# A change to a kernel

A Trainium2 kernel in raw Bass. Each change is traced through the code before it is run; then its result is given, and at the end why.

## The inputs

From the reference program:

~~~python
D_MODEL = 2048
BATCH = 1
SEQ = 512
DEPTH = 1
DEC_BATCH = 8
DEC_SEQ = 1
PAST_LEN = 2048
PAGE_SIZE = 128
HEAD_DIM = 128
N_HEADS = D_MODEL // HEAD_DIM
N_KV_HEADS = 4
KV_GROUP = N_HEADS // N_KV_HEADS
ATT_WIDTH = N_HEADS * HEAD_DIM
KV_WIDTH = N_KV_HEADS * HEAD_DIM
IDX_HEADS = 16
IDX_DIM = 128
IDX_SCALE = (IDX_HEADS * IDX_DIM) ** -0.5
TOPK_MAX = 256
Q_BLOCK = 128
POOL_WINDOWS = (2, 4, 8, 16)
POOL_GROUPS = 4
POOL_WIDTH = D_MODEL // 2
POOL_GROUP_DIM = POOL_WIDTH // POOL_GROUPS
POOL_STATE = max(POOL_WINDOWS) - 1
ROPE_THETA = 10000.0
EPS = 1e-6
IN_SIZES = (ATT_WIDTH, KV_WIDTH, KV_WIDTH, IDX_HEADS * IDX_DIM, IDX_DIM, IDX_HEADS,
            ATT_WIDTH, POOL_WIDTH, POOL_WIDTH, D_MODEL, D_MODEL)
IN_WIDTH = sum(IN_SIZES)
kernel_name = 'dsa_pool_gated_hybrid_step'
_drawn_inputs = setup_inputs
def setup_inputs(seed: int = 0) -> dict:
    key = jax.random.key(seed)
    ks = jax.random.split(key, 20)
    f = jnp.float32
    n_pages = PAST_LEN // PAGE_SIZE
    n_used = DEC_BATCH * n_pages
    n_pool = n_used + max(n_used // 4, 1)
    def nrm(k, shape, s):
        return jax.random.normal(k, shape, f) * s
    page_table = jax.random.permutation(ks[8], n_pool)[:n_used].reshape(DEC_BATCH, n_pages).astype(jnp.int32)
    return {
        'x_prompt': nrm(ks[0], (BATCH, SEQ, D_MODEL), 1.0),
        'x_sample': nrm(ks[1], (DEC_BATCH, DEC_SEQ, D_MODEL), 1.0),
        'c_prompt': nrm(ks[2], (BATCH, D_MODEL), 1.0),
        'c_sample': nrm(ks[3], (DEC_BATCH, D_MODEL), 1.0),
        'cache_k': nrm(ks[4], (DEPTH, n_pool, PAGE_SIZE, N_KV_HEADS, HEAD_DIM), 1.0),
        'cache_v': nrm(ks[5], (DEPTH, n_pool, PAGE_SIZE, N_KV_HEADS, HEAD_DIM), 1.0),
        'cache_kidx': nrm(ks[6], (DEPTH, n_pool, PAGE_SIZE, IDX_DIM), 1.0),
        'state_pool': nrm(ks[7], (DEPTH, DEC_BATCH, POOL_STATE, POOL_WIDTH), 1.0),
        'page_table': page_table,
        'g_norm': 1.0 + nrm(ks[9], (DEPTH, D_MODEL), 0.01),
        'w_ada': nrm(ks[10], (DEPTH, D_MODEL, 3 * D_MODEL), 0.5 * D_MODEL ** -0.5),
        'b_ada': nrm(ks[11], (DEPTH, 3 * D_MODEL), 0.01),
        'w_in': nrm(ks[12], (DEPTH, D_MODEL, IN_WIDTH), D_MODEL ** -0.5),
        'w_pool': nrm(ks[13], (DEPTH, POOL_GROUPS, POOL_GROUP_DIM, POOL_GROUP_DIM), POOL_GROUP_DIM ** -0.5),
        's_pool': 1.0 + nrm(ks[14], (DEPTH, POOL_WIDTH), 0.1),
        'w_a_proj': nrm(ks[15], (DEPTH, ATT_WIDTH, D_MODEL), ATT_WIDTH ** -0.5),
        'w_b_proj': nrm(ks[16], (DEPTH, POOL_WIDTH, D_MODEL), POOL_WIDTH ** -0.5),
        'w_out': nrm(ks[17], (DEPTH, D_MODEL, D_MODEL), D_MODEL ** -0.5),
        'g_final': 1.0 + nrm(ks[18], (D_MODEL,), 0.01),
    }
def setup_inputs(seed=0):
    import zlib
    import numpy as np
    out = dict(_drawn_inputs(seed))
    spreads = {}
    factors = {'g_norm': 5.916, 'b_ada': 4.969, 'g_final': 5.658}
    for name, (base, spread) in spreads.items():
        noise = np.random.default_rng([zlib.crc32(name.encode()), seed]).standard_normal(out[name].shape)
        drawn = base * np.exp(spread * noise) if base else spread * noise
        out[name] = __import__('jax').numpy.asarray(drawn.astype(out[name].dtype))
    for name, factor in factors.items():
        out[name] = (out[name] * factor).astype(out[name].dtype)
    return out
~~~

## The kernel

This version passes the check below. Parts that the changes do not touch are left out, as marked.

~~~python
from contextlib import ExitStack
import numpy as np
import concourse.bass as bass
import concourse.mybir as mybir
F32 = mybir.dt.float32
F32R = mybir.dt.float32r
BF16 = mybir.dt.bfloat16
U32 = mybir.dt.uint32
I32 = mybir.dt.int32
ALU = mybir.AluOpType
ACT = mybir.ActivationFunctionType
AX = mybir.AxisListType
P = 128
D = 2048
KT = D // P
SEQ = 512
NB = 8
TOK = SEQ + NB
HALF = TOK // 2
QT = TOK - P
HEADS = 16
KVH = 4
PAST = 2048
PAGES = PAST // P
TOPK_P = 128
TOPK_S = 256
# ... lines 27 to 35 left out
C_GA, C_U, C_GB, C_MA, C_MB = 5264, 7312, 8336, 9360, 11408
CHUNKS = 4 * NB
ADA_CHUNKS = [4, 5, 6, 7, 0, 1, 2, 3]
# ... lines 39 to 44 left out
RING_SEM = [RING_AT[u] % STAGES for u in range(ADA_UNITS)]
RING_USE = [RING_SEM[:u].count(RING_SEM[u]) for u in range(ADA_UNITS)]
# ... lines 47 to 58 stand in the diff
GATED = 8
S_AT = [(0, 0), (1, 0), (0, 128), (2, 0)]
PT_AT = {(qb, kb): sum(4 - k for k in range(kb)) + qb - kb for kb in range(4) for qb in range(kb, 4)}
class Chain:
# ... lines 63 to 67 left out
    def step(self, ins):
        self.count(ins)
        self.eng.wait_ge(self.sem, self.at + self.k)
# ... lines 71 to 75 left out
    def leave(self, times):
        assert self.k == self.per, (self.k, self.per)
# ... lines 78 to 80 left out
def build(nc, t, out):
# ... lines 82 to 88 left out
    def at(name, off, shape, dt=F32):
        size = int(np.prod(shape[1:])) * (2 if dt == BF16 else 4)
        assert off + size <= 229368 - BASE, (name, off, size)
# ... lines 92 to 102 left out
    sgaS = at("sgaS", A0 + 5376, [P, HEADS, NB])
    attS = at("attS", A0 + 5888, [P, HEADS, NB])
    A1 = A0 + 6400
    xs = at("xs", A1, [NB, D])
    scoreS = at("scoreS", A1, [NB, PAST + 8])
    ys = at("ys", A1, [NB, D])
    A2 = A1 + 8256
    TAIL = A2 + 78336
# ... lines 111 to 181 left out
    big1 = at("big1", A2, [P, KT, TOK])
# ... lines 183 to 193 left out
    Z = A2 + 66560
# ... lines 195 to 199 left out
    idxS = at("idxS", TAIL + 1664, [NB, TOPK_S], U32)
    idx8 = at("idx8", TAIL + 2688, [NB, 8], U32)
    rowT = at("rowT", TAIL + 2752, [P, 2, NB], U32)
    ptf = at("ptf", TAIL + 2816, [NB, PAGES])
    pti = at("pti", TAIL + 2880, [NB, PAGES], I32)
    ksel = [at("ksel0", Z + 5216, [P, 2, 512]), at("ksel1", A2 + 12 * 2080, [P, 2, 512])]
    vsel = [at("vsel0", Z + 9312, [P, 2, 512]), at("vsel1", A2 + 14 * 2080, [P, 2, 512])]
    rowf = at("rowf", A1, [NB, 6, 256])
# ... lines 208 to 253 left out
    banks = [ps[:, j, 0:HALF] for j in range(3)] + [acc[p][:, j, 0:HALF] for p in (1, 0) for j in range(2)]
    banks.append(ps[:, 3, 0:HALF])
# ... lines 256 to 262 stand in the diff
    lo_ready = [sem(f"lo_ready{p}") for p in range(2)]
    unit_done = [sem(f"unit_done{p}") for p in range(2)]
    acc_free = [sem(f"acc_free{p}") for p in range(2)]
    S = sem
    bulk_landed = [sem(f"bulk_landed{i}") for i in range(4)]
    gate_stored = [sem(f"gate{i}_stored") for i in range(2)]
    TOKENS_LANDED = 16
    GATES_LANDED = 16 * (PAIRS + 2)
    def block_landed(i):
        return TOKENS_LANDED + 16 * (i + 1)
    ksel_new, ksel_landed = ([sem(f"ksel_{n}{p}") for p in range(2)] for n in ("new", "landed"))
    vsel_new, vsel_landed = ([sem(f"vsel_{n}{p}") for p in range(2)] for n in ("new", "landed"))
# ... lines 275 to 277 left out
    def quarter(w, kq, c):
        return w[kq * 512:(kq + 1) * 512, bass.ds(c, 512)].rearrange("(k p) n -> p k n", p=P)
# ... lines 280 to 294 stand in the diff
    @block.sync
    def _(sp):
# ... lines 297 to 308 left out
        def load_early(e, first=False):
            load(*early_at(e), cols(w_in, C_MB + P * e), first=first)
# ... lines 311 to 316 left out
        for i in range(4):
            sp.dma_start(x_tok[:, i, :], t["x_prompt"][0, i * P:(i + 1) * P, :]).then_inc(bulk_landed[i], 16)
# ... lines 319 to 341 left out
        def load_block(i, feature_half, k_half, freed, count):
            sp.wait_ge(freed, count)
            sp.dma_start(block_of(feature_half, k_half).rearrange("p (k n) -> p k n", n=P),
                         block_cols(i, feature_half, k_half)).then_inc(bulk_landed[2 * feature_half + k_half], 16)
# ... lines 346 to 354 left out
        sp.wait_ge(S("block_lo"), OPS - 1)
        load(Q_A, 1, cols(w_in, C_KI))
        sp.wait_ge(S("block_lo"), OPS)
        load(Q_A + 1, 0, cols(w_in, C_QI))
        sp.wait_ge(S("block_used"), OPS)
# ... lines 360 to 370 left out
        for h in range(2):
            load(Q_C + h, 0, cols(w_in, C_Q + P * h))
            load(Q_C + h, 1, cols(w_in, C_GA + P * h))
# ... lines 374 to 377 left out
        sp.dma_start(out["k_s"], stok[:, 0, :]).then_inc(S("out_front"), 16)
        sp.dma_start(out["v_s"], stok[:, 1, :]).then_inc(S("out_front"), 16)
        with sp.Fori(2, HEADS) as h:
            load(Q_C + h, 0, cols(w_in, C_Q + P * h))
            load(Q_C + h, 1, cols(w_in, C_GA + P * h))
        load(Q_D, 0, cols(w_in, C_U))
        load(Q_D, 1, cols(w_in, C_U + P))
        load(Q_D + 1, 0, cols(w_in, C_GB))
        load(Q_D + 1, 1, cols(w_in, C_GB + P))
# ... lines 387 to 391 left out
        for g in range(4):
            if g:
                load(Q_D + 2 * g + 1, 0, cols(w_in, C_GB + 256 * g))
                load(Q_D + 2 * g + 1, 1, cols(w_in, C_GB + 256 * g + P))
            if g < 3:
                load(Q_D + 2 * g + 2, 0, cols(w_in, C_U + 256 * g + 256))
                load(Q_D + 2 * g + 2, 1, cols(w_in, C_U + 256 * g + 256 + P))
            else:
                load(Q_E, 0, cols(w_b, P * B_ORDER[0]))
                load(Q_E, 1, cols(w_b, P * B_ORDER[1]))
# ... lines 402 to 404 left out
        sp.dma_start(pti[:], t["page_table"]).then_inc(S("pt_landed"), 16)
        sp.wait_ge(S("mix_mm"), 8)
        for x in range(2):
            sp.wait_ge(gate_stored[x], 16 * (PAIRS + PLAIN // 2))
        for g in (1, 2, 3, 0):
            if g == 3:
                sp.wait_ge(S("out_pool"), 16 * 9)
            sp.dma_start(big2[:, 4 * g:4 * g + 4, :], mb_dram[4 * g:4 * g + 4].rearrange("e p n -> p e n")
                         ).then_inc(bulk_landed[g], 16)
            if g == 1:
                load(Q_E + 1, 0, cols(w_b, P * B_ORDER[2]))
                load(Q_E + 1, 1, cols(w_b, P * B_ORDER[3]))
        for n in range(4, KT):
            load(Q_E + n // 2, n % 2, cols(w_b, P * B_ORDER[n]))
            i = (n - 4) // 2
            if n % 2 == 0 and i < 4:
# ... lines 421 to 423 left out
                    sp.wait_ge(S("corr_mm"), i)
                sp.dma_start(corr_unit[:].rearrange("p (k n) -> p k n", n=512), quarter(w_in, i, C_MB)
# ... lines 426 to 432 stand in the diff
        load(Q_F2, 1, cols(w_a, P))
        sp.wait_ge(S("sa_oT"), NB)
        for k in range(KT):
# ... lines 436 to 441 stand in the diff
            sp.dma_start(gate_row[:], t["b_ada"][0:1, 2 * D + 512 * c:2 * D + 512 * (c + 1)].broadcast_to([NB + 1, 512])
                         ).then_inc(S("gate_bias_landed"), 16)
# ... lines 444 to 448 left out
        for n in range(2, 2 * 8):
            load(Q_F2 + n // 2, n % 2, cols(w_a, P * n))
# ... lines 451 to 453 left out
            c, part = divmod(n - 4, 3)
            if n >= 4 and part < 2:
                load_gate_unit(4 * c + 2 * part)
                load_gate_unit(4 * c + 2 * part + 1)
            if n >= 7 and part == 0:
# ... lines 459 to 461 left out
        for kq in range(2):
            load(Q_G, kq, quarter(w_out, kq, 0))
# ... lines 464 to 467 left out
        for kq in range(2, 4):
            sp.wait_ge(S("sample_used"), kq - 1)
            load(Q_G + 1, kq - 2, quarter(w_out, kq, 0))
# ... lines 471 to 479 left out
        for c in range(1, 4):
            for kq in range(4):
                sp.wait_ge(S("sample_used"), 4 * c + kq - 1)
                load(Q_G + 2 * c + kq // 2, kq % 2, quarter(w_out, kq, 512 * c))
# ... lines 484 to 493 left out
    def _(pool):
# ... lines 495 to 520 left out
        for j in range(1, 8):
            for u in range(4 * j - 1, 4 * j + 3):
                gather(u)
            lo(Q_B + (j + 2) // 2, j % 2)
# ... lines 525 to 549 left out
        lo(Q_C + 1, 0)
        pool.wait_ge(S("out_front"), 6 * 16)
        head_parts(0)
        with pool.Fori(1, HEADS - 1) as h:
            lo(Q_C + h, 1)
            lo(Q_C + h + 1, 0)
            head_parts(h)
        lo(Q_C + HEADS - 1, 1)
        lo(Q_C + HEADS, 0)
        head_parts(HEADS - 1, last=True)
        lo(Q_D, 1)
        with pool.Fori(Q_D + 1, Q_E) as q:
            lo(q, 0)
            lo(q, 1)
        with pool.Fori(Q_E, Q_F1) as q:
            lo(q, 0, n=1024)
            lo(q, 1, n=1024)
        lo(Q_F1, 0)
        lo(Q_F1, 1)
# ... lines 569 to 574 left out
                    bounds_check=rows.shape[0] - 1, oob_is_err=False).then_inc(landed[b % 2], 16)
        def select_keys(b):
# ... lines 577 to 590 stand in the diff
        with pool.Fori(Q_G, Q_END) as q:
            lo(q, 0)
            lo(q, 1)
    @block.scalar
    def _(act):
# ... lines 596 to 613 left out
        def squares(i):
            n, x = (P, x_tok[:, i, :]) if i < 4 else (NB, xs[:])
            act.wait_ge(bulk_landed[i] if i < 4 else S("xs_landed"), 16)
# ... lines 617 to 632 left out
        def act_high(g, shifted=False):
            if shifted and g < 3:
                act.wait_ge(S("act_spent"), g + 1)
# ... lines 636 to 640 left out
        def early_out(e):
# ... lines 642 to 647 left out
            act.dma_start(mb_dram[e], xstage[p][:]).then_inc(gate_stored[p], 16)
# ... lines 649 to 679 left out
        def block_high(n):
            i, o = divmod(n, 7)
            if o == A11:
                act.wait_ge(bulk_landed[0], block_landed(i))
            elif o == A12:
                act.wait_ge(bulk_landed[1], block_landed(i))
            elif o == A22:
                act.wait_ge(bulk_landed[3], block_landed(i))
# ... lines 688 to 694 stand in the diff
                act.wait_ge(unit_done[0], 4)
            nc.scalar.copy(op_hi[slot(n)][:], SOURCE[o]).then_inc(S("block_hi"), 1)
        def plain_gate(e):
# ... lines 698 to 701 left out
            act.dma_start(mb_dram[e], gate_out[p][:]).then_inc(gate_stored[p], 16)
        def pair_gate(i, x):
            act.wait_ge(S("block_comb"), COMBS * i + (6 if x else 7))
# ... lines 705 to 707 left out
            act.dma_start(mb_dram[PLAIN + 2 * i + x], gate_out[x][:]).then_inc(gate_stored[x], 16)
        def copy_first(i):
            act.wait_ge(S("block_used"), 7 * i + A11 + 1)
            if i:
                act.wait_ge(S("block_comb"), COMBS * (i - 1) + 2)
            nc.scalar.copy(held[0][:], banks[7 * i % 8]).then_inc(S("block_copy"), 1)
        act.wait_ge(unit_done[0], Q_A)
# ... lines 715 to 727 left out
        for n in range(OPS):
# ... lines 729 to 731 left out
            if n + 4 < OPS:
                block_high(n + 4)
            elif n == OPS - 2:
                act.wait_ge(S("block_used"), OPS - 1)
                hi(Q_A, 1)
            elif n == OPS - 1:
                act.wait_ge(S("block_used"), OPS)
                hi(Q_A + 1, 0)
# ... lines 740 to 743 left out
        pair_gate(PAIRS - 1, 0)
# ... lines 745 to 819 left out
        with act.Fori(1, HEADS) as h:
# ... lines 821 to 825 left out
        for g in range(4):
            q = Q_D + 2 * g
# ... lines 828 to 841 left out
        for n in range(2, KT):
            hi(Q_E + n // 2, n % 2, n=1024)
# ... lines 844 to 850 left out
        hi(Q_F1, 0)
        hi(Q_F1, 1)
        act.wait_ge(acc_free[0], N_F1)
        act.wait_ge(acc_free[1], N_F1)
        def att_high(k):
            act.wait_ge(stage_landed[k % STAGES], 16 * (STAGE_ADA[k % STAGES] + k // STAGES + 1))
            nc.scalar.copy(act_hi[:, k, 0:SEQ], att_stage[k % STAGES][:])
            nc.scalar.copy(act_hi[:, k, SEQ:TOK], attS[:, k, :]).then_inc(S("att_hi_ready"), 1)
# ... lines 859 to 875 stand in the diff
                    att_high(k)
            if n:
# ... lines 878 to 891 stand in the diff
            hi(q + 1, 0)
            hi(q + 1, 1)
        hi(Q_G, 0)
        for k in range(KT):
            if k < 12:
                act.wait_ge(S("act_spent"), 6 + k // 4 + 1)
            elif k == 12:
                hi(Q_G, 1)
            act.wait_ge(S("m_ready"), k + 1)
            nc.scalar.activation(act_hi[:, k, :], big2[:, k, :], ACT.Copy, scale=0.5).then_inc(S("m_hi_ready"), 1)
        def out_squares(c, first=False, final=False):
            for q in (Q_G + 2 * c, Q_G + 2 * c + 1):
                if not (final and q == Q_END - 1):
# ... lines 905 to 928 left out
        with act.Fori(1, 3) as c:
# ... lines 930 to 932 left out
    def _(dve):
        v = nc.vector
        chain = Chain(dve, sem("dve_chain"))
        step = chain.step
        def inverse_root(n, c, count):
            var, root, tmp = ss[0:n, c], rstd[0:n, c], newton[0:n, c]
            dve.wait_ge(S("root_ready"), count)
            step(v.tensor_scalar(var, var, 1.0 / D, EPS, ALU.mult, ALU.add))
# ... lines 941 to 943 left out
            step(v.tensor_scalar(tmp, tmp, -0.5, 1.5, ALU.mult, ALU.add))
# ... lines 945 to 983 left out
        pg = pgf[:].rearrange("p n b -> p (n b)")
        step(v.scalar_tensor_tensor(pg, pg, 32.0, lane.broadcast_to([P, 4 * NB]), ALU.mult, ALU.add))
        v.tensor_copy(pgr[:], pg).then_inc(S("front_set"), 1)
# ... lines 987 to 1057 left out
        def block_sum(i, o):
            if o == S1:
                dve.wait_ge(bulk_landed[2], block_landed(i))
                dve.wait_ge(bulk_landed[3], block_landed(i))
# ... lines 1062 to 1065 left out
            elif o == S3:
                dve.wait_ge(bulk_landed[0], block_landed(i))
# ... lines 1068 to 1078 left out
        def plus(i, o, src, dst):
            dve.wait_ge(S("block_used"), 7 * i + o + 1)
            v.tensor_tensor(dst, banks[(7 * i + o) % 8], src[:], ALU.add).then_inc(S("block_comb"), 1)
        def made(i, n):
            dve.wait_ge(S("block_comb"), COMBS * i + n)
        def combine(i, o):
# ... lines 1085 to 1090 left out
            if o == A12:
                dve.wait_ge(gate_stored[0], 16 * (i + PLAIN // 2))
                plus(i, A12, held[0], c0[:, first])
            if o == S3:
# ... lines 1095 to 1098 left out
                dve.wait_ge(gate_stored[1], 16 * (i + PLAIN // 2))
# ... lines 1100 to 1106 left out
        dve.wait_ge(unit_done[0], Q_A)
# ... lines 1108 to 1140 left out
        dve.wait_ge(S("block_used"), OPS)
# ... lines 1142 to 1159 left out
        def index_query(i, p, first=False):
# ... lines 1161 to 1164 left out
            dst, part = qiT[p][:, P:TOK], swp[:, P:TOK]
            dve.wait_ge(unit_done[p], Q_A + 1 + i + 1)
            v.tensor_tensor(dst, src, cosT[:, P:TOK], ALU.mult)
            v.tensor_tensor(part[0:64], src[64:128], sinT[64:128, P:TOK], ALU.mult)
            v.tensor_tensor(part[64:128], src[0:64], sinT[0:64, P:TOK], ALU.mult).then_inc(acc_free[p], 1)
            dve.wait_ge(acc_free[p], N_A + 1 + i + 1)
# ... lines 1171 to 1209 left out
        dve.wait_ge(gate_stored[0], 16 * (PAIRS + PLAIN // 2))
        dve.wait_ge(gate_stored[1], 16 * (PAIRS + PLAIN // 2))
# ... lines 1212 to 1253 left out
        def body_c(h, first=False):
# ... lines 1255 to 1286 left out
            dve.wait_ge(acc_free[1], N_C + h + 1)
            v.tensor_scalar(sgaS[:, h, :], silu_ga[:, h % GATED, SEQ:TOK], 0.5, None, ALU.mult).then_inc(S("sga_ready"), 1)
# ... lines 1289 to 1306 left out
        def late_round(r):
            a = scoreS[:, 0:PAST + 1]
            step(v.max(max8[0:NB], a))
            step(v.max_index(idx8[:], max8[0:NB], a))
            chain.count(v.tensor_copy(idxS[:, 8 * r + 128:8 * r + 136], idx8[:]))
            step(v.match_replace(a, max8[0:NB], a, TAKEN))
        dve.wait_ge(S("attn_evac"), HEADS + 1)
        step(v.tensor_scalar(spT, spT, 0.5, None, ALU.mult))
        for g, w in enumerate(WINDOWS):
            for p in range(2):
                j = 2 * g + p
                dve.wait_ge(unit_done[p], Q_D + 2 * g + 1)
# ... lines 1319 to 1329 left out
                while s < w:
                    step(v.tensor_tensor(win[n % 2][:, 2 * s - 1:], src[:, 2 * s - 1:], src[:, s - 1:16 + SEQ - s],
                                         ALU.add))
# ... lines 1333 to 1340 left out
                step(v.tensor_reduce(wsum8[:], ext[p][:, :, 16 - w:16], AX.X, ALU.add))
# ... lines 1342 to 1348 left out
            for p in range(2):
# ... lines 1350 to 1353 left out
                v.scalar_tensor_tensor(halves(e_back[:]), halves(e_back[:]), 1.0, accv[p], ALU.add, ALU.mult
                                       ).then_inc(acc_free[p], 1)
                dve.wait_ge(acc_free[p], N_D + 2 * g + 2)
                dve.wait_ge(S("mix_mm"), j + 1)
                v.scalar_tensor_tensor(halves(s_back[:]), ps[:, 2:4, 0:HALF], spT[:, j:j + 1], halves(e_back[:]),
                                       ALU.mult, ALU.mult).then_inc(S("pg_ready"), 1)
                dve.wait_ge(S("pool_hi_ready"), j + 1)
# ... lines 1361 to 1371 stand in the diff
                dve.wait_ge(S("corr_mm"), 4)
                v.tensor_copy(corr_rows[:], ps[:, 0, :]).then_inc(S("early_step"), 1)
            if n == 11:
                dve.wait_ge(S("corr_mm"), 5)
                dve.wait_ge(bulk_landed[0], GATES_LANDED)
                v.tensor_scalar(early_bias, early_cols[:, :, 0], 0.5, None, ALU.mult)
                v.tensor_tensor(big2[:, 0:EARLY, SEQ:TOK], big2[:, 0:EARLY, SEQ:TOK], early_cols[:, :, 1:9], ALU.add
                                ).then_inc(S("early_step"), 1)
            if j % 4 == 0 and j:
                dve.wait_ge(bulk_landed[j // 4], GATES_LANDED)
            if j == 0:
                dve.wait_ge(S("egb_ready"), 9)
# ... lines 1384 to 1446 stand in the diff
        step(v.memset(gate_wide[:], 0.0))
        v.tensor_copy(gate_wide[:, :, 0:NB + 1], cT).then_inc(S("gate_wide_ready"), 1)
# ... lines 1449 to 1452 left out
        for j in range(KT):
            i, p = j // 2, j % 2
            if j == KT - 1:
# ... lines 1456 to 1459 left out
                v.tensor_scalar(sm[:, 0:KT - 1, 0:NB], big2[:, 0:KT - 1, SEQ:TOK], 0.5, None, ALU.mult
                                ).then_inc(S("sm_ready"), 1)
# ... lines 1462 to 1467 stand in the diff
            v.tensor_tensor(big2[:, j, :], big1[:, j, :], big2[:, j, :], ALU.add).then_inc(S("m_ready"), 1)
            c, part = divmod(j - 3, 3)
            if j >= 3 and part == 1 and c < 4:
                dve.wait_ge(S("gate_used"), 4 * c + 4)
                dve.wait_ge(S("gate_bias_landed"), 16 * (c + 1))
                for g in range(3):
                    step(v.tensor_tensor(gate_row[:], ps[32 * g:32 * g + NB + 1, 0, :], gate_row[:], ALU.add))
                v.tensor_tensor(gate_row[:], ps[96:96 + NB + 1, 0, :], gate_row[:], ALU.add
# ... lines 1476 to 1481 left out
        def out_rows(c, i, done, count):
# ... lines 1483 to 1486 left out
            v.tensor_tensor(y, y, xch[:, i, :], ALU.add).then_inc(S("y_added"), 1)
        def sample_halves(c):
            dve.wait_ge(S("sample_used"), 4 * c + 4)
            step(v.tensor_copy(srow[:], acc[0][0:NB, 0, :]))
            for g in (1, 2):
                step(v.tensor_tensor(srow[:], acc[0][32 * g:32 * g + NB, 0, :], srow[:], ALU.add))
            v.tensor_tensor(srow[:], acc[0][96:96 + NB, 0, :], srow[:], ALU.add).then_inc(S("srow_ready"), 1)
        def sample_rows(c):
# ... lines 1495 to 1497 left out
            v.tensor_tensor(y, y, srow[:], ALU.add).then_inc(S("ys_added"), 1)
# ... lines 1499 to 1509 left out
        out_rows(0, 3, unit_done[1], Q_G + 2)
        times_g(0, (0, 4, 1, 2, 3))
        def norm_group(g):
            rows = ROW_GROUPS[g]
            dve.wait_ge(S("ssy_ready"), 15 + 2 + g)
            v.tensor_reduce(ss[:, rows], ssq[:, rows, :], AX.X, ALU.add).then_inc(S("ssy_sum"), 1)
# ... lines 1516 to 1548 left out
    def _(pe):
        mm = nc.tensor.matmul
        def tile(q, p, fills, kt=KT, hi_=act_hi, lo_=act_lo, parts=None, free=True, between=None,
                 spent=None, ks=range(KT), parts_done=0, hi_first=False, query=False):
            if free:
                pe.wait_ge(acc_free[p], fills)
            dst = acc[p]
            spans = [(dst[:, 0, 0:QT], slice(P, TOK))] if query else [
                (dst[:, a, 0:HALF], slice(a * HALF, (a + 1) * HALF)) for a in range(2)]
            if hi_first:
                pe.wait_ge(hi_ready[p], q + p)
                for k in range(KT):
                    for x in (hi_, lo_):
                        for o, s in spans:
                            mm(o, whi[p][:, k * P:(k + 1) * P], x[:, k, s], start=(k == 0 and x is hi_), stop=False)
                    if between is not None and k % 4 == 3:
                        between(k // 4)
                pe.wait_ge(lo_ready[p], q + p)
                for k in range(KT):
                    for o, s in spans:
                        last = mm(o, wlo[p][:, k * P:(k + 1) * P], hi_[:, k, s], start=False, stop=(k == KT - 1))
                last.then_inc(unit_done[p], 1)
                return
            pe.wait_ge(lo_ready[p], q + p)
            for k in ks[0:kt]:
                if parts is not None:
                    pe.wait_ge(parts, parts_done + k + 1)
                wh, wl = whi[p][:, k * P:(k + 1) * P], wlo[p][:, k * P:(k + 1) * P]
                for n, (w, x) in enumerate(((wh, hi_), (wh, lo_), (wl, hi_))):
                    for o, s in spans:
                        last = mm(o, w, x[:, k, s], start=(k == 0 and n == 0), stop=(k == kt - 1 and n == 2))
                if k == kt - 1:
                    last.then_inc(unit_done[p], 1)
                elif spent is not None and k % 4 == 3:
                    last.then_inc(spent, 1)
                if between is not None and k % 4 == 3:
                    between(k // 4)
# ... lines 1586 to 1597 left out
        def pair_product(i, o):
# ... lines 1599 to 1608 left out
            elif n >= 8:
# ... lines 1610 to 1612 left out
                else:
                    pe.wait_ge(S("block_comb"), COMBS * j + {S2: 1, A12: 2, S3: 3, S1: 5, A22: 6, S4: 7}[last_o])
# ... lines 1615 to 1622 left out
            last.then_inc(S("block_used"), 1)
# ... lines 1624 to 1632 left out
        def mod_columns(c):
# ... lines 1634 to 1638 left out
            part, g = divmod(ADA_CHUNKS[c], 4)
# ... lines 1640 to 1659 left out
        def token_columns(i):
            pe.wait_ge(bulk_landed[i], 16)
# ... lines 1662 to 1715 left out
        def units_in_second(part):
            if part % 2:
                unit(19 + part)
                unit(20 + part)
        def units_in_third(part):
            if part < 3:
                unit(24 + 2 * part)
                unit(25 + 2 * part)
        tile(*early_at(2), 1, hi_first=True, between=units_in_second)
        tile(*early_at(3), 1, between=units_in_third, spent=S("act_spent"))
# ... lines 1726 to 1734 left out
        pe.wait_ge(gate_stored[0], 16 * 2)
        tile(*early_at(5), 2)
# ... lines 1737 to 1742 stand in the diff
        def score(h, p):
            pe.wait_ge(S("qi_ready"), h + 1)
# ... lines 1745 to 1750 left out
        tile(Q_A + 1, 1, N_A + 1, hi_first=True, query=True)
        pe.wait_ge(acc_free[0], N_A + 2)
# ... lines 1753 to 1760 left out
        def first_score(part):
            if part == 1:
                pe.wait_ge(S("ki_ready"), 3)
                score(0, 0)
        tile(Q_A + 2, 0, N_A + 2, between=first_score, query=True)
        score(1, 1)
        tile(Q_A + 2, 1, N_A + 2, query=True)
        score(2, 0)
        with pe.Fori(2, 8) as i:
            tile(Q_A + 1 + i, 0, N_A + 1 + i, query=True)
            score(2 * i - 1, 1)
            tile(Q_A + 1 + i, 1, N_A + 1 + i, query=True)
# ... lines 1773 to 1813 left out
        for j in range(8):
            if j >= 6:
                pe.wait_ge(S("kv_ready"), j - 1)
            tile(Q_B + j // 2, j % 2, N_B + j // 2, free=j < 6,
                 between=(lambda s: chunk_stages(4 * j - 4 + s)) if j else None)
# ... lines 1819 to 1822 left out
        tile(Q_C, 0, N_C, between=lambda s: chunk_stages(CHUNKS - 4 + s))
# ... lines 1824 to 1846 left out
        def values(hp1):
# ... lines 1848 to 1850 left out
            for kb in range(3):
                n = PT_AT[kb, kb]
                cut, part = slice(n * P, (n + 4 - kb) * P), slice(kb * P, (kb + 1) * P)
# ... lines 1854 to 1929 left out
        for n in range(KT):
            tile(Q_E + n // 2, n % 2, N_E + n // 2, kt=8, hi_=pool_hi, lo_=pool_lo,
# ... lines 1932 to 1936 left out
        def row_numbers():
            pe.wait_ge(S("rows_ready"), 1)
            for hf in range(2):
                last = tr(ps[:, 3, hf * NB:(hf + 1) * NB], rowf[:, 5, hf * P:(hf + 1) * P], ident[0:NB, 0:NB])
            last.then_inc(S("rowf_T"), 1)
        def keys_T(b):
            pe.wait_ge(ksel_landed[b % 2], 32 * (b // 2 + 1))
            for kv in range(KVH):
                for hf in range(2):
                    last = tr(ps[:, kv // 2, (kv % 2) * 256 + hf * P:(kv % 2) * 256 + (hf + 1) * P],
                              ksel[b % 2][:, hf, kv * P:(kv + 1) * P], ident[:])
            last.then_inc(S("sa_T"), 1)
        def sample_logits(b):
            pe.wait_ge(S("sa_ka"), b + 1)
            pe.wait_ge(S("sa_kd"), b + 1)
            for kv in range(KVH):
                last = mm(ps[32 * kv:32 * kv + 32, 2, 0:256], qSm[:, 64 * b + 16 * kv:64 * b + 16 * kv + 32],
                          kselT[:, kv, :], start=True, stop=True)
            last.then_inc(S("sa_qk"), 1)
        def sample_prob_T(b):
            pe.wait_ge(S("sa_prob"), b + 1)
            for hf in range(2):
                last = tr(ps[:, 2, 256 + hf * P:256 + (hf + 1) * P], pS[:, hf * P:(hf + 1) * P], ident[:])
            last.then_inc(S("sa_pT"), 1)
        def sample_values(b):
            pe.wait_ge(S("sa_pst"), b + 1)
            pe.wait_ge(vsel_landed[b % 2], 32 * (b // 2 + 1))
            if b:
                pe.wait_ge(S("sa_o"), b)
                pe.wait_ge(S("attS_ready"), b)
            else:
                pe.wait_ge(S("rows_ready"), 2)
            for hf in range(2):
                for kv in range(KVH):
                    last = mm(ps[32 * kv:32 * kv + 32, 3, 64:192], pST[:, 16 * hf + 4 * kv:16 * hf + 4 * kv + 32],
                              vsel[b % 2][:, hf, kv * P:(kv + 1) * P], start=(hf == 0), stop=(hf == 1))
            last.then_inc(S("sa_pv"), 1)
        def sample_columns(b):
# ... lines 1975 to 1996 stand in the diff
                pe.wait_ge(S("gate_wide_ready"), 1)
# ... lines 1998 to 2003 left out
        def gate_steps(n, quarter_done):
            c, part = divmod(n - 3, 3)
            if n < 3 or c >= 4:
                return
            if part < 2 and quarter_done == 3:
                gate_product(4 * c + 2 * part)
                gate_product(4 * c + 2 * part + 1)
        tile(Q_F2, 0, N_F2, parts=S("att_split"))
        for n in range(1, 2 * 8):
            tile(Q_F2 + n // 2, n % 2, N_F2 + n // 2, between=lambda part: gate_steps(n, part),
                 spent=S("act_spent") if n == 15 else None)
        def out_chunk(c, first=False, final=False):
# ... lines 2016 to 2025 left out
            for kq, i in products:
                q, p = Q_G + 2 * c + kq // 2, kq % 2
# ... lines 2028 to 2031 left out
                if kq == 0:
# ... lines 2033 to 2036 left out
                    elif i in (0, 4):
                        pe.wait_ge(acc_free[0], N_G)
# ... lines 2039 to 2101 left out
~~~

## The check

Each version is built for the chip and then run in the instruction-level simulator with its race detector on. The run must end, and the outputs must be finite and agree with the reference within bounds. A version can fail by a data race, a semaphore race, a deadlock, NaN or inf, wrong values, a read of memory that it has not written, or a refusal by the build. The simulator fills memory that was never written with NaN and refuses most reads of bytes that still belong to an earlier tile.

## Change 1, to the kernel above

~~~diff
--- before.py
+++ after.py
@@ -47,12 +47,16 @@
 STAGE_ADA = [RING_SEM.count(i) for i in range(STAGES)]
 EARLY = 4
 PLAIN = 6
-Q_A, Q_B, Q_C, Q_D, Q_E, Q_F1, Q_F2, Q_G, Q_END = 3, 12, 16, 32, 40, 48, 56, 64, 72
-N_A, N_B, N_C, N_D, N_E, N_F1, N_F2, N_G = 3, 12, 14, 30, 38, 46, 54, 62
-PAIRS = (KT - PLAIN) // 2
+Q_A, Q_B, Q_C, Q_D, Q_E, Q_F1, Q_F2, Q_G, Q_END = 3, 12, 16, 32, 40, 48, 54, 62, 70
+N_A, N_B, N_C, N_D, N_E, N_F1, N_F2, N_G = 3, 12, 14, 30, 38, 46, 52, 60
+A_TILES = 12
+B_PAIRS = (KT - PLAIN) // 2
+PAIRS = B_PAIRS + (KT - A_TILES) // 2
 KH = KT // 2
 OPS = 7 * PAIRS
 SUMS, COMBS = 4, 7
+LATE_ROUNDS = [(0,), (1, 2), (3,), (4, 5), (6,), (7, 8), (9,), (10,)]
+LATE_IN_D = 11
 A11, S1, S2, A12, S3, A22, S4 = range(7)
 B_ORDER = list(range(EARLY, KT)) + list(range(EARLY))
 OFF = [0, 128, 384, 768, 1280]
@@ -256,7 +260,7 @@
     early_cols = ps[:, 2, 0:9 * EARLY].rearrange("p (e b) -> p e b", b=9)
     att_dram = nc.dram_tensor("att_dram", (HEADS, P, SEQ), F32).ap()
     gate_dram = nc.dram_tensor("gate_dram", (NB + 1, D), F32).ap()
-    mb_dram = nc.dram_tensor("mb_dram", (KT, P, TOK), F32).ap()
+    mb_dram = nc.dram_tensor("mb_dram", (PLAIN + 2 * PAIRS, P, TOK), F32).ap()
     raw_landed = [sem(f"raw_landed{p}") for p in range(2)]
     stage_landed = [sem(f"stage_landed{i}") for i in range(STAGES)]
     hi_ready = [sem(f"hi_ready{p}") for p in range(2)]
@@ -280,15 +284,20 @@
     def early_at(e):
         return ((e + 1) // 2, 1 - e % 2)
     def block_cols(i, feature_half, k_half):
-        c = C_MB + P * (PLAIN + 2 * i + feature_half)
+        tile_of = PLAIN + 2 * i if i < B_PAIRS else A_TILES + 2 * (i - B_PAIRS)
+        c = (C_MB if i < B_PAIRS else C_MA) + P * (tile_of + feature_half)
         return w_in[k_half * KH * P:(k_half + 1) * KH * P, c:c + P].rearrange("(k p) n -> p k n", p=P)
     def block_of(feature_half, k_half):
         return raw[feature_half][:, k_half * KH * P:(k_half + 1) * KH * P]
     SOURCE = {A11: block_of(0, 0), A12: block_of(0, 1), A22: block_of(1, 1), S1: sum1[:],
               S2: block_of(0, 0), S3: block_of(1, 0), S4: block_of(0, 1)}
     SUM_COUNT = {S1: 1, S3: 2, S2: 3, S4: 4}
+    SLOTS = [(n + 2) % 4 for n in range(OPS - 5)] + [3, 0, 1, 3, 0]
+    assert SLOTS[OPS - 9:OPS - 5] == [2, 3, 0, 1]
     def slot(n):
-        return (n + 2) % 4
+        return SLOTS[n]
+    def slot_freed(n):
+        return max(m for m in range(n) if SLOTS[m] == SLOTS[n]) + 1
     def halves(ap):
         return ap.rearrange("p (a n) -> p a n", a=2)
     block = ctx.enter_context(nc.Block())
@@ -426,7 +435,7 @@
                              ).then_inc(S("weights_landed"), 16)
         load(Q_F1, 0, cols(w_in, C_MA))
         load(Q_F1, 1, cols(w_in, C_MA + P))
-        with sp.Fori(1, 8) as i:
+        with sp.Fori(1, A_TILES // 2) as i:
             load(Q_F1 + i, 0, cols(w_in, C_MA + 256 * i))
             load(Q_F1 + i, 1, cols(w_in, C_MA + 256 * i + P))
         load(Q_F2, 0, cols(w_a, 0))
@@ -436,6 +445,8 @@
             if k >= STAGES:
                 sp.wait_ge(S("att_split"), k - STAGES + 1)
             sp.dma_start(att_stage[k % STAGES][:], att_dram[k]).then_inc(stage_landed[k % STAGES], 16)
+        sp.dma_start(big1[:, A_TILES:KT, :], mb_dram[KT:KT + KT - A_TILES].rearrange("e p n -> p e n")
+                     ).then_inc(bulk_landed[1], 16)
         def load_gate_bias(c):
             if c:
                 sp.wait_ge(S("gate_stored"), 16 * c)
@@ -577,14 +588,14 @@
             select(ksel, t["cache_k"], b, ksel_new, ksel_landed)
         def select_values(b):
             select(vsel, t["cache_v"], b, vsel_new, vsel_landed)
-        for n in range(1, 2 * (Q_F2 - Q_F1) + 1):
+        pool.wait_ge(S("rows_ready"), 2)
+        select_keys(0)
+        for n in range(1, A_TILES + 1):
             lo(Q_F1 + (n + 1) // 2, (n + 1) % 2)
-            if n == 4:
-                pool.wait_ge(S("rows_ready"), 2)
-            if 0 <= n - 4 < NB:
-                select_keys(n - 4)
-            if 0 <= n - 5 < NB:
-                select_values(n - 5)
+            if n < NB:
+                select_keys(n)
+            if n - 1 < NB:
+                select_values(n - 1)
         with pool.Fori(Q_F2 + 1, Q_G) as q:
             lo(q, 0)
             lo(q, 1)
@@ -688,7 +699,7 @@
             else:
                 act.wait_ge(S("block_sum"), SUMS * i + SUM_COUNT[o])
             if n >= 4:
-                act.wait_ge(S("block_used"), n - 3)
+                act.wait_ge(S("block_used"), slot_freed(n))
             elif slot(n) >= 2:
                 act.wait_ge(unit_done[1], 3)
             else:
@@ -859,17 +870,17 @@
         def new_rows(dst, new, b, landed):
             for hf in range(2):
                 act.dma_start(dst[b % 2][:, hf, :], new[b:b + 1, :].broadcast_to([P, 512])).then_inc(landed[b % 2], 16)
-        for n in range(2 * (Q_F2 - Q_F1) + 1):
-            if n == 3:
+        for n in range(A_TILES + 1):
+            if n == 0:
                 act.wait_ge(S("out_front"), 6 * 16)
                 for b in range(2):
                     new_rows(ksel, out["k_s"], b, ksel_new)
                     new_rows(vsel, out["v_s"], b, vsel_new)
-            if 0 <= n - 6 < NB:
-                act.wait_ge(S("sa_nm"), n - 5)
+            if 0 <= n - 2 < NB:
+                act.wait_ge(S("sa_nm"), n - 1)
                 nc.scalar.activation(pS[:], ps[:, 2, 0:256], ACT.Exp, bias=nmq[:, 0:1], scale=ATT_SCALE,
                                      accum_out=sumq[:, 0:1]).then_inc(S("sa_exp"), 1)
-            if n == 2 * (Q_F2 - Q_F1):
+            if n == A_TILES:
                 act.wait_ge(S("attS_ready"), NB)
                 for k in range(12):
                     act.wait_ge(S("act_spent"), 3 + k // 4 + 1)
@@ -878,14 +889,14 @@
                 q, p = Q_F1 + (n - 1) // 2, (n - 1) % 2
                 hi(q + 1, p)
                 nc.scalar.activation(halves(big1[:, n - 1, :]), accv[p], ACT.Tanh, scale=0.5).then_inc(acc_free[p], 1)
-            if 0 <= n - 5 < NB:
-                act.wait_ge(S("sa_T"), n - 4)
+            if 0 <= n - 1 < NB:
+                act.wait_ge(S("sa_T"), n)
                 nc.scalar.copy(kselT[:, 0:2, :].rearrange("p a n -> p (a n)"), ps[:, 0, :]).then_inc(S("sa_ka"), 1)
-                if n - 3 < NB:
-                    new_rows(ksel, out["k_s"], n - 3, ksel_new)
-                if 0 <= n - 6 and n - 4 < NB:
-                    act.wait_ge(S("sa_pv"), n - 5)
-                    new_rows(vsel, out["v_s"], n - 4, vsel_new)
+                if n + 1 < NB:
+                    new_rows(ksel, out["k_s"], n + 1, ksel_new)
+                if 0 <= n - 2 and n < NB:
+                    act.wait_ge(S("sa_pv"), n - 1)
+                    new_rows(vsel, out["v_s"], n, vsel_new)
         for k in range(12, KT):
             att_high(k)
         with act.Fori(Q_F2, Q_G - 1) as q:
@@ -1361,11 +1372,26 @@
                 dve.wait_ge(S("pg_ready"), j + 1)
                 v.tensor_tensor(pool_lo[:, j, :], s_back[:], pool_hi[:, j, :].bitcast(F32), ALU.subtract
                                 ).then_inc(S("pool_ready"), 1)
-                late_round(j)
+                for x in LATE_ROUNDS[j]:
+                    late_round(x)
         dve.wait_ge(S("out_pool"), 9 * 16)
         dve.wait_ge(S("pool_ready"), 8)
         step(v.memset(bWide[:], 0.0))
         v.tensor_copy(bWide[:, :, 0:NB + 1], mB[:]).then_inc(S("early_step"), 1)
+        r = [rowf[:, n, :] for n in range(6)]
+        def positions():
+            dve.wait_ge(S("pt_landed"), 16)
+            step(v.tensor_copy(ptf[:], pti[:]))
+            step(v.tensor_copy(r[0], idxS[:]))
+            v.tensor_scalar(r[3], r[0], float(PAST), 1e6, ALU.is_ge, ALU.mult)
+            step(v.tensor_scalar(r[1].bitcast(U32), idxS[:], 7, None, ALU.logical_shift_right))
+            step(v.tensor_copy(r[2], r[1].bitcast(U32)))
+            step(v.scalar_tensor_tensor(r[3], r[2], -float(P), r[3], ALU.mult, ALU.add))
+            step(v.tensor_tensor(r[3], r[3], r[0], ALU.add))
+        def add_pages(pages):
+            for pg in pages:
+                step(v.tensor_scalar(r[4], r[2], float(pg), ptf[:, pg:pg + 1], ALU.is_equal, ALU.mult))
+                step(v.scalar_tensor_tensor(r[3], r[4], float(P), r[3], ALU.mult, ALU.add))
         for n, j in enumerate(B_ORDER):
             p = n % 2
             if n == 10:
@@ -1384,63 +1410,49 @@
             dve.wait_ge(unit_done[p], Q_E + n // 2 + 1)
             v.scalar_tensor_tensor(halves(big2[:, j, :]), halves(big2[:, j, :]), 1.0, accv[p], ALU.add, ALU.mult
                                    ).then_inc(acc_free[p], 1)
-            if n % 2 == 0:
-                late_round(8 + n // 2)
-        r = [rowf[:, n, :] for n in range(6)]
-        def positions():
-            dve.wait_ge(S("pt_landed"), 16)
-            step(v.tensor_copy(ptf[:], pti[:]))
-            step(v.tensor_copy(r[0], idxS[:]))
-            v.tensor_scalar(r[3], r[0], float(PAST), 1e6, ALU.is_ge, ALU.mult)
-            step(v.tensor_scalar(r[1].bitcast(U32), idxS[:], 7, None, ALU.logical_shift_right))
-            step(v.tensor_copy(r[2], r[1].bitcast(U32)))
-            step(v.scalar_tensor_tensor(r[3], r[2], -float(P), r[3], ALU.mult, ALU.add))
-            step(v.tensor_tensor(r[3], r[3], r[0], ALU.add))
-        def add_pages(pages):
-            for pg in pages:
-                step(v.tensor_scalar(r[4], r[2], float(pg), ptf[:, pg:pg + 1], ALU.is_equal, ALU.mult))
-                step(v.scalar_tensor_tensor(r[3], r[4], float(P), r[3], ALU.mult, ALU.add))
+            if n % 2 == 0 and n // 2 < KT - LATE_IN_D:
+                late_round(LATE_IN_D + n // 2)
+            if n == 9:
+                positions()
+            if 10 <= n < 14:
+                add_pages(range(4 * n - 40, 4 * n - 36))
+            if n == 14:
+                v.tensor_copy(r[5], r[3]).then_inc(S("rows_ready"), 1)
         def att_low(k):
             dve.wait_ge(S("att_hi_ready"), k + 1)
             v.tensor_tensor(act_lo[:, k, 0:SEQ], att_stage[k % STAGES][:], act_hi[:, k, 0:SEQ].bitcast(F32), ALU.subtract)
             v.tensor_tensor(act_lo[:, k, SEQ:TOK], attS[:, k, :], act_hi[:, k, SEQ:TOK].bitcast(F32), ALU.subtract
                             ).then_inc(S("att_split"), 1)
-        for n in range(2 * (Q_F2 - Q_F1) + 1):
-            if 0 <= n - 6 < NB:
-                b = n - 6
+        for n in range(A_TILES + 1):
+            if 0 <= n - 2 < NB:
+                b = n - 2
                 dve.wait_ge(S("sa_qk"), b + 1)
                 step(v.reduce_max(mxq[:, 0:1], ps[:, 2, 0:256], AX.X))
                 v.tensor_scalar(nmq[:, 0:1], mxq[:, 0:1], -ATT_SCALE, None, ALU.mult).then_inc(S("sa_nm"), 1)
                 dve.wait_ge(S("sa_exp"), b + 1)
                 step(v.reciprocal(rq[:, 0:1], sumq[:, 0:1]))
                 v.tensor_scalar(pS[:], pS[:], rq[:, 0:1], None, ALU.mult).then_inc(S("sa_prob"), 1)
-            if n == 2 * (Q_F2 - Q_F1):
+            if n == A_TILES:
                 for k in range(KT):
                     att_low(k)
             if n == 0:
-                positions()
-            if n < 4:
-                add_pages(range(4 * n, 4 * n + 4))
-            if n == 3:
-                v.tensor_copy(r[5], r[3]).then_inc(S("rows_ready"), 1)
-            if n == 4:
                 dve.wait_ge(S("rowf_T"), 1)
                 v.tensor_copy(rowT[:].rearrange("p a b -> p (a b)"), ps[:, 3, 0:2 * NB]).then_inc(S("rows_ready"), 1)
                 step(v.memset(pST[:], 0.0))
-            if 0 <= n - 6 < NB:
+            if 0 <= n - 2 < NB:
                 dve.wait_ge(S("sa_pT"), b + 1)
                 v.tensor_copy(pST[:, 0:32].rearrange("p (k g) -> p k g", g=4),
                               ps[:, 2, 256:512].rearrange("p (k x) -> p k x", x=32)[:, :, 0:4]).then_inc(S("sa_pst"), 1)
-            if 0 <= n - 5 < NB:
-                dve.wait_ge(S("sa_T"), n - 4)
+            if 0 <= n - 1 < NB:
+                dve.wait_ge(S("sa_T"), n)
                 v.tensor_copy(kselT[:, 2:4, :].rearrange("p a n -> p (a n)"), ps[:, 1, :]).then_inc(S("sa_kd"), 1)
-            if 0 <= n - 7 < NB:
-                dve.wait_ge(S("sa_oT"), n - 6)
-                v.tensor_tensor(attS[:, :, n - 7].rearrange("p (k g) -> p k g", g=4),
+            if 0 <= n - 3 < NB:
+                dve.wait_ge(S("sa_oT"), n - 2)
+                v.tensor_tensor(attS[:, :, n - 3].rearrange("p (k g) -> p k g", g=4),
                                 ps[:, 3, 256:384].rearrange("p (k x) -> p k x", x=32)[:, :, 0:4],
-                                sgaS[:, :, n - 7].rearrange("p (k g) -> p k g", g=4), ALU.mult
+                                sgaS[:, :, n - 3].rearrange("p (k g) -> p k g", g=4), ALU.mult
                                 ).then_inc(S("attS_ready"), 1)
-            if 0 <= n - 6 < NB:
+            if 0 <= n - 2 < NB:
                 dve.wait_ge(S("sa_pv"), b + 1)
                 v.tensor_copy(oS[:], ps[:, 3, 64:192]).then_inc(S("sa_o"), 1)
         dve.wait_ge(S("att_split"), KT)
@@ -1462,6 +1474,8 @@
                 for k in range(12):
                     m_low(k)
             dve.wait_ge(unit_done[p], Q_F2 + i + 1)
+            if j == A_TILES:
+                dve.wait_ge(bulk_landed[1], GATES_LANDED + 16)
             v.scalar_tensor_tensor(halves(big1[:, j, :]), halves(big1[:, j, :]), 1.0, accv[p], ALU.add, ALU.mult
                                    ).then_inc(acc_free[p], 1)
             dve.wait_ge(acc_free[p], N_F2 + i + 1)
@@ -1737,6 +1751,7 @@
         for i in range(PAIRS):
             for o in range(7):
                 pair_product(i, o)
+        pe.wait_ge(S("block_comb"), COMBS * (PAIRS - 1) + 5)
         tile(Q_A, 1, N_A, hi_first=True)
         pe.wait_ge(S("block_comb"), COMBS * PAIRS)
         tile(Q_A + 1, 0, N_A, hi_first=True, query=True)
@@ -1975,22 +1990,22 @@
             pe.wait_ge(S("sa_o"), b + 1)
             tr(ps[:, 3, 256:384], oS[:], ident[:]).then_inc(S("sa_oT"), 1)
         def sample_steps(n, part):
-            if part == 1 and n == 4:
+            if part == 1 and n == 0:
                 row_numbers()
-            if part == 1 and 0 <= n - 7 < NB:
-                sample_columns(n - 7)
-            if part == 1 and 0 <= n - 6 < NB:
-                sample_prob_T(n - 6)
-            if part == 1 and 0 <= n - 5 < NB:
-                keys_T(n - 5)
-            if part == 3 and 0 <= n - 6 < NB:
-                sample_values(n - 6)
-            if part == 3 and 0 <= n - 5 < NB:
-                sample_logits(n - 5)
-        tile(Q_F1, 0, N_F1, hi_first=True)
-        for n in range(1, 2 * (Q_F2 - Q_F1)):
+            if part == 1 and 0 <= n - 3 < NB:
+                sample_columns(n - 3)
+            if part == 1 and 0 <= n - 2 < NB:
+                sample_prob_T(n - 2)
+            if part == 1 and 0 <= n - 1 < NB:
+                keys_T(n - 1)
+            if part == 3 and 0 <= n - 2 < NB:
+                sample_values(n - 2)
+            if part == 3 and 0 <= n - 1 < NB:
+                sample_logits(n - 1)
+        tile(Q_F1, 0, N_F1, hi_first=True, between=lambda part: sample_steps(0, part))
+        for n in range(1, A_TILES):
             tile(Q_F1 + n // 2, n % 2, N_F1 + n // 2, between=lambda part: sample_steps(n, part),
-                 spent=S("act_spent") if n == 15 else None)
+                 spent=S("act_spent") if n == A_TILES - 1 else None)
         def gate_product(u):
             pe.wait_ge(S(f"gate_landed{u % 2}"), 16 * (u // 2 + 1))
             if u == 0:
~~~

### Trace

1. The diff in order.
 - Constants: Q_F2..Q_END and N_F2, N_G move; A_TILES=12, PAIRS=5+2=7, OPS=49; late rounds get a table.
 - `mb_dram` grows to 6+14=20 tiles.
 - `block_cols` adds C_MA tiles; `SLOTS` and `slot_freed` drive op_hi reuse.
 - SP: F1 loads stop at 6 pairs; new DMA into `big1[:, 12:16, :]` on bulk_landed[1].
 - Pool: key and value gathers start four tiles earlier.
 - ACT: waits on `slot_freed(n)`; sample work shifts by four.
 - DVE: late rounds packed in D; positions and pages move into E; sample work shifts; new wait at j == 12.
 - PE: new block_comb wait before tile(Q_A, 1); row_numbers goes into the first F1 tile (ps bank 3).

2. Tile numbering. F1 has 12 tiles, or 6 q values: Q_F2=48+6=54, N_F2=46+6=52. F2 and G keep 8 each: Q_G=62, Q_END=70, N_G=60. SP loads Q_F1 and then `Fori(1, 6)`, up to Q_F1+5. Pool's lo runs n=1..12, from (Q_F1+1,0) to (Q_F1+6,1)=(Q_F2,1), and its Fori resumes at Q_F2+1. ACT's `hi(q + 1, p)` at n=12 reaches (Q_F2,1). Each unit is covered once.

3. Are the four missing MA tiles produced? i=5 gives tile_of=12, i=6 gives 14, with C_MA. `pair_gate` stores to `mb_dram[PLAIN + 2 * i + x]`: 16,17,18,19. The SP source is `mb_dram[KT:KT + KT - A_TILES]`=[16:20], into big1 12..15. The RAW is ordered by SP's earlier `sp.wait_ge(gate_stored[x], 16 * (PAIRS + PLAIN // 2))`, 160 each: three plain and seven pair stores. The body of pair_gate is left out; the MB tiles and the MA tiles are finished by the same form, `+1.0` times accv, so one tanh form serves both.

4. Does the big1 DMA overwrite live bytes? big1 rows are 2080 bytes. ksel1 is at A2+12*2080, 4096 bytes, in rows 12-13; vsel1 at A2+14*2080, in rows 14-15. They overlap the destination. SP issues after `sp.wait_ge(S("sa_oT"), NB)`. The eighth sa_oT follows `pe.wait_ge(S("sa_o"), b + 1)`, DVE's sa_o follows `sa_pv` 8, and keys_T(7) precedes that on PE. The gathers landed before these reads, through ksel_landed and vsel_landed. ACT's tanh now stops at `big1[:, 11, :]`. Closed.

5. Counts on bulk_landed[1]. Tokens 16, blocks 16*7, big2 16: GATES_LANDED=144. The new DMA raises it to 160, the value waited for at j == 12. Can the j=4 wait of 144 be met by the new increments? That wait is passed by DVE at E's n=0 (B_ORDER starts at 4), while the new DMA needs sa_oT 8, which needs DVE's F1 work. It is ordered. DVE's j=12 wait does not block SP, because the DMA is issued before the F2 loads from n=2 on; its preceding stage waits are met by att_low at n=12 of F1. Closed.

6. Slots. SLOTS[0:44]=(n+2)%4, then 3,0,1,3,0 for n=44..48; entries 40..43 are 2,3,0,1, as asserted. For 4<=n<44 slot_freed is n-3, the old value. n=44: slot 3 last used by 41, wait 42. n=45: slot 0 by 42, wait 43. n=46: 44. n=47: slot 3 by 44, wait 45. n=48: slot 0 by 45, wait 46. Is the tighter wait a cycle? `block_high(48)` is issued in ACT's trip 44 and needs op 45; hi(45) was issued in trip 41, and op 45's bank was last used by op 37. No dependence returns to op 48. The block_lo code is left out; a low part formed from op_hi must follow block_hi, which already implies the slot is free.

7. Handover to weights. The test `slot(n) >= 2` waits unit_done[1], so slots 2,3 share memory with parity 1 and 0,1 with parity 0. `hi(Q_A, 1)` follows block_used OPS-1: op 47 is in slot 3 and op 48 in slot 0, so parity 1 is free. `hi(Q_A + 1, 0)` waits for all 49. With the plain formula op 48 would sit in slot 2; the table avoids that. Raw: the last two ops are A22 (raw[1]) and S4 (raw[0]), matching block_lo OPS-1 and OPS.

8. PSUM banks. Ops 42..48 take list entries 2,3,4,5,6,7,0. Entries 3,4 are acc[1], holding S1 and S2. The acc_free wait in tile(Q_A,1) does not count their reads, and S1's come last. The added wait is `COMBS * (PAIRS - 1) + 5`=47, and the printed map gives S2:1 and S1:5, so both are evacuated. Entries 5,6 are acc[0], holding A12 and S3; tile(Q_A+1,0) waits for 49, every comb. DVE's combs need block_used and gate stores, neither behind Q_A. Closed.

9. Late rounds. D runs 0..10 through LATE_ROUNDS, eight entries. E runs 11+n//2 for n=0,2,4,6,8: 11..15. That is 16 rounds; the last columns are 8*15+128=248..255. rowf at A1 aliases scoreS, so does positions() come too early? It is at n == 9, after round 15, whose `step(v.match_replace(...))` is waited. Page groups at n=10..13 cover 0..15, and r[5] is copied at n == 14, after the last step. `x` leaves j intact, and late_round's r is its own parameter. The page_table DMA is issued by SP before its mb loads, so pt_landed cannot hold E.

10. Row numbers. PE's tile(Q_F1,0) calls sample_steps(0,1) inside hi_first and waits rows_ready 1, incremented at E's n=14. Bank 3 was last read by DVE in the printed D code, earlier in its stream. DVE's n == 0 waits rowf_T 1 and raises rows_ready to 2. Pool has issued lo(Q_F1,0) and lo(Q_F1,1) before its wait on 2, so PE can finish that tile. No cycle.

11. Sample pipeline, shifted by four. Trip 0: ACT writes new rows for b=0,1; Pool gathers keys 0. Trip 1: keys_T(0), sa_T 1, ACT copies kselT and refills ksel[0] for b=2; logits(0) at part 3. Trip 2: sa_nm 1, exp, prob_T(0), values(0); ACT waits sa_pv 1 and refills vsel[0] for b=2. Pool at n=3: lo first, then keys 3, whose rows come from ACT's trip 2 after sa_T 2. Last: values(7) at n=9, columns(7) at n=10, attS_ready 8 at DVE's n=10, before ACT's wait at n=12. sample_values(0) waits rows_ready 2, protecting bank 3.

12. Do the earlier new_rows at n=0 hit live bytes? ACT has passed acc_free[0] and acc_free[1] at N_F1, so every E tile has been multiplied and evacuated, and the corr_mm waits at n<=11 are behind DVE. Full allocations at Z and TAIL are left out, so an alias alive only in F1's first three tiles cannot be excluded. DVE's pST memset follows rowf_T, hence PE's E work: MATMULs complete in program order (the Trainium skill, "TensorE: Matmul & The Clock Gate").

13. act_spent: tile n == 11 gives three increments, as tile 15 did; ACT's 3+k//4+1 is unchanged, and so are F2's later counts.

14. Weighing. No printed line yields a fault. The riskiest access is the new DMA over ksel1 and vsel1, closed by `sp.wait_ge(S("sa_oT"), NB)`; next is acc[1] at Q_A, closed by the new block_comb wait. The remaining risk is unseen aliasing in the earlier start and the unprinted block code. The forecast is a pass.

Verdict before the run: it passes the check (chance of passing: 82 in 100).

### Result

The version passed the check. It also gave the right result on a Trainium2 chip.

## Why change 1 passed

A near version failed with a data race:

~~~text
PsumBankConflict: PSUM bank conflict (core 0): PE WRITE(acc1) and the earlier DVE READ(acc1) both use PSUM bank 2, partitions 0-31, and nothing orders them: the earlier instruction is DVE instruction #280 and engine PE is only synchronized with DVE instructions through #276.
Prior Instruction I-3203 : DVE TensorTensor wait:S[block_used]>=44 out=[dt.float32@gate_out1_112_set+260:[[520, 128], [1, 260]]] in=[dt.float32@acc1_set:[[1024, 128], [1, 260]], dt.float32@held2_110_set:[[260, 128], [1, 260]]] op=AluOpType.add  update:S[block_comb]++1
[cut]
~~~

From that version to this one:

~~~diff
--- before.py
+++ after.py
@@ -1752,4 +1752,5 @@
             for o in range(7):
                 pair_product(i, o)
+        pe.wait_ge(S("block_comb"), COMBS * (PAIRS - 1) + 5)
         tile(Q_A, 1, N_A, hi_first=True)
         pe.wait_ge(S("block_comb"), COMBS * PAIRS)
~~~

The easiest place to break was the handover from the pair products to `tile(Q_A, 1, N_A, hi_first=True)`, which writes `acc[1]`. With `OPS` = 49, the last seven products, ops 42 to 48, use `banks` entries 2, 3, 4, 5, 6, 7, 0. Entries 3 and 4 are the two banks of `acc[1]`, so S1 (op 43) and S2 (op 44) end there. The `acc_free` wait inside `tile` does not count those reads.

The near version lacked only `pe.wait_ge(S("block_comb"), COMBS * (PAIRS - 1) + 5)`. Its message names a DVE add reading `acc1` after `block_used` >= 44, which is `7 * i + o + 1` for i=6 and S1. PE was synchronized only through DVE #276, and the read is #280. The added wait is for 47, and the printed map puts S1 fifth in its pair and S2 first, so both are out.

Before the change `OPS` was 35. The last seven products used entries 4, 5, 6, 7, 0, 1, 2, so S1 and S2 fell in `acc[0]`, behind the full `COMBS * PAIRS` wait. Only A11 was in `acc[1]`, and its ACT copy likely precedes `hi(Q_A, 1)`.

The rule comes from the message. The skill's PSUM page says the same of one bank and quadrant.

The trace in hindsight. The forecast was right. Step 8 decided it: it placed S1 and S2 in `acc[1]` and recounted the wait as 47, which is the race the near version shows. Step 3 leaned on the left-out body of `pair_gate`, step 6 on the unprinted low-part code, step 7 on slot memory inferred from the waits, and step 12 left aliases at `Z` and `TAIL` open. The passing run settles these for the simulator, and the right result on the chip agrees. The protection of the older kernel's op 27, also in `acc[1]`, stays unshown, since the deciding lines are left out.

To carry over. When a change alters how many products rotate through shared PSUM banks, recompute which banks the last products hold. Check that the next user of each bank waits for the read that empties it.
